# A change to a kernel

A Trainium2 kernel in raw Bass. Each change is traced through the code before it is run; then its result is given, and at the end why.

## The inputs

From the reference program:

~~~python
D_MODEL = 1024
BATCH = 1
SEQ = 512
DEPTH = 2
N_MIXERS = 2
N_RET_LAYERS = (DEPTH + 1) // 2
N_DIFF_LAYERS = DEPTH // 2
RMS_EPS = 1e-6
RET_HEADS = 4
RET_DK = D_MODEL // RET_HEADS
RET_DV = 2 * RET_DK
RET_CHUNK = 128
ROPE_BASE = 10000.0
RET_IN = 2 * RET_HEADS * RET_DK + 2 * RET_HEADS * RET_DV
DIFF_HEADS = 8
DIFF_DH = D_MODEL // (2 * DIFF_HEADS)
DIFF_DV = 2 * DIFF_DH
DIFF_IN = 4 * DIFF_HEADS * DIFF_DH + DIFF_HEADS * DIFF_DV
Q_BLOCK = 128
NEG_BIG = -1e30
REL_BUCKETS = 32
REL_MAX_EXACT = REL_BUCKETS // 2
REL_MAX_DIST = 128
D_FF = -(-8 * D_MODEL // (3 * 256)) * 256
kernel_name = "hybrid_retention_diffattn_sandwich"
_drawn_inputs = setup_inputs
def setup_inputs(seed: int = 0) -> dict:
    key = jax.random.key(seed)
    ks = jax.random.split(key, 12)
    f32 = jnp.float32
    nrm = jax.random.normal
    return {
        "x": nrm(ks[0], (BATCH, SEQ, D_MODEL), f32),
        "norm_gains": 1.0 + 0.05 * nrm(ks[1], (DEPTH, 4, D_MODEL), f32),
        "ret_w_in": nrm(ks[2], (N_RET_LAYERS, D_MODEL, RET_IN), f32) * D_MODEL ** -0.5,
        "ret_w_out": nrm(ks[3], (N_RET_LAYERS, RET_HEADS * RET_DV, D_MODEL), f32)
                     * (RET_HEADS * RET_DV) ** -0.5,
        "diff_w_in": nrm(ks[4], (N_DIFF_LAYERS, D_MODEL, DIFF_IN), f32) * D_MODEL ** -0.5,
        "diff_w_out": nrm(ks[5], (N_DIFF_LAYERS, DIFF_HEADS * DIFF_DV, D_MODEL), f32)
                      * (DIFF_HEADS * DIFF_DV) ** -0.5,
        "diff_lambda": 0.1 * nrm(ks[6], (N_DIFF_LAYERS, 4, DIFF_DH), f32),
        "diff_subln": 1.0 + 0.05 * nrm(ks[7], (N_DIFF_LAYERS, DIFF_DV), f32),
        "rel_bias_table": 0.5 * nrm(ks[8], (REL_BUCKETS, DIFF_HEADS), f32),
        "ffn_w_gate": nrm(ks[9], (DEPTH, D_MODEL, D_FF), f32) * D_MODEL ** -0.5,
        "ffn_w_up": nrm(ks[10], (DEPTH, D_MODEL, D_FF), f32) * D_MODEL ** -0.5,
        "ffn_w_down": nrm(ks[11], (DEPTH, D_FF, D_MODEL), f32) * D_FF ** -0.5,
    }
def setup_inputs(seed=0):
    import zlib
    import numpy as np
    out = dict(_drawn_inputs(seed))
    spreads = {}
    factors = {}
    for name, (base, spread) in spreads.items():
        noise = np.random.default_rng([zlib.crc32(name.encode()), seed]).standard_normal(out[name].shape)
        drawn = base * np.exp(spread * noise) if base else spread * noise
        out[name] = __import__('jax').numpy.asarray(drawn.astype(out[name].dtype))
    for name, factor in factors.items():
        out[name] = (out[name] * factor).astype(out[name].dtype)
    return out
~~~

## The kernel

This version passes the check below. Parts that the changes do not touch are left out, as marked.

~~~python
from contextlib import ExitStack
import concourse.bass as bass
import numpy as np
from concourse import mybir
F32 = mybir.dt.float32
F32R = mybir.dt.float32r
BF16 = mybir.dt.bfloat16
ACT = mybir.ActivationFunctionType
ALU = mybir.AluOpType
AX_X = mybir.AxisListType.X
P = 128
S = 512
D = 1024
ST = S // P
KT = D // P
EPS = 1e-6
BANK = 512
RET_HEADS = 4
RET_DK = D // RET_HEADS
RET_DV = 2 * RET_DK
DIFF_HEADS = 8
DIFF_DH = D // (2 * DIFF_HEADS)
# ... lines 23 to 28 left out
D_FF = -(-8 * D // (3 * 256)) * 256
# ... lines 30 to 36 left out
RETO_U = RET_N * RET_HEADS
RETO_N = RET_HEADS * RET_DV // (2 * P)
FFN_N = FT // 2
PLAIN = 2
GU_U = [RETO_U + RETO_N, 0]
DN_U = [GU_U[0] + 2 * PLAIN, 0]
DIFF_U = DN_U[0] + FFN_N
DIFF_N = 4
DIFFO_U = DIFF_U + DIFF_N * GROUPS
DIFFO_N = KT // 2
GU_U[1] = DIFFO_U + DIFFO_N
DN_U[1] = GU_U[1] + 2 * PLAIN
CLOSERS = [(RETO_U, RETO_N), (DN_U[0], FFN_N), (DIFFO_U, DIFFO_N), (DN_U[1], FFN_N)]
CLOSER_BASE = [sum(n for _, n in CLOSERS[:c]) for c in range(4)]
PRIME = 2
# ... lines 52 to 70 left out
def build(nc, A, out):
    bias_rows = nc.dram_tensor("bias_rows", (DIFF_HEADS, 640), F32, kind="Internal").ap()
    bias_tiles = nc.dram_tensor("bias_tiles", (DIFF_HEADS, P, S), F32, kind="Internal").ap()
    with ExitStack() as ctx:
        def sb(name, shape, dt=F32, within=ctx):
            return within.enter_context(nc.sbuf_tensor(name, shape, dt))
        def sem(name):
            return ctx.enter_context(nc.semaphore(name))
        x = sb("x", [P, ST, D])
# ... lines 80 to 86 left out
        g_pre = sb("g_pre", [P, D])
        tmp = sb("tmp", [P, 3, D])
        ident = sb("ident", [P, P])
        junk = sb("junk", [P, D], BF16)
        ssq = sb("ssq", [P, 16])
        rstd = sb("rstd", [P, 16])
# ... lines 93 to 101 left out
        g_post = sb("g_post", [P, D])
# ... lines 103 to 120 left out
            act_lo = [sb(f"act_lo{i}", [P, 2, S], F32R, ffn) for i in range(3)]
            t4_hi = sb("t4_hi", [P, HALF], F32R, ffn)
            t4_lo = sb("t4_lo", [P, HALF], F32R, ffn)
            mix = sb("mix", [P, 2, BANK], within=ffn)
        with ExitStack() as diff:
            oT = sb("oT", [P, KT, S], within=diff)
            q_hi = sb("q_hi", [P, GROUP, S], F32R, diff)
            q_lo = sb("q_lo", [P, GROUP, S], F32R, diff)
            k_hi = sb("k_hi", [P, GROUP, S], F32R, diff)
            k_lo = sb("k_lo", [P, GROUP, S], F32R, diff)
            v_parts = sb("v_parts", [P, ST, GROUP, 2, DIFF_DV], F32R, diff)
            o_n = [sb(f"o_n{j}", [P, ST, P], within=diff) for j in range(GROUP)]
            nbias = [sb(f"nbias{j}", [P, S], within=diff) for j in range(GROUP)]
            sb("under_spare", [P, 2 * UNIT], within=diff)
            aT_hi = sb("aT_hi", [P, PACKED], F32R, diff)
            aT_lo = sb("aT_lo", [P, PACKED], F32R, diff)
            lg0 = sb("lg0", [P, 2, PACKED], within=diff)
        act_parts = [*zip(act_hi, act_lo), (q_hi, q_lo), (k_hi, k_lo)]
        lg = [lg0[:], tmp[:].rearrange("p a d -> p (a d)")[:, 0:2 * PACKED].rearrange("p (i n) -> p i n", i=2)]
        ps = ctx.enter_context(nc.psum_tensor("ps", [P, 8 * BANK], F32))
        def bank(b, n=1):
            return ps[:, b * BANK:(b + n) * BANK]
        def scores(t, i):
            at = 4 * BANK + 256 * i if t == 1 else 2 * BANK * i + OFF[t] - 256
            return ps[:, at:at + (t + 1) * P]
        turned_maps = ps[:, 4 * BANK + 256:7 * BANK]
        oT_bank = (5, 6)
        last_oT_bank = (4, 6)
        o_bank = (1, 5)
        q_bank, k_bank, v_bank = (7, 0), (0, 7), (5, 6)
        raw_in = [sem(f"raw_in{i}") for i in range(2)]
        w_hi_made = sem("w_hi_made")
        w_split = sem("w_split")
        w_used = sem("w_used")
        first_in = sem("first_in")
        first_hi_made = sem("first_hi_made")
        first_split = sem("first_split")
        w_pool = sem("w_pool")
        a_hi_made = sem("a_hi_made")
        a_split = sem("a_split")
        x_in = [sem(f"x_in{t}") for t in range(ST)]
        const_in = sem("const_in")
        cs_in = sem("cs_in")
        gpre_in = sem("gpre_in")
        gpost_in = sem("gpost_in")
        rel_in = sem("rel_in")
        lam_in = sem("lam_in")
        decay_in = sem("decay_in")
        nbias_in = [sem(f"nbias_in{j}") for j in range(GROUP)]
        bias_stored = sem("bias_stored")
        bias_spread = sem("bias_spread")
        out_done = sem("out_done")
        set_up = sem("set_up")
        bias_mm = sem("bias_mm")
        bias_cp = sem("bias_cp")
        warm = sem("warm")
        lam_sum = sem("lam_sum")
        lam_exp = sem("lam_exp")
        lam_made = sem("lam_made")
        row_done = sem("row_done")
# ... lines 181 to 187 stand in the diff
        pre_rstd = sem("pre_rstd")
        pre_scaled = sem("pre_scaled")
        pre_turned = sem("pre_turned")
        h_hi_made = sem("h_hi_made")
        h_split = sem("h_split")
        rot_mul = sem("rot_mul")
        rot_made = sem("rot_made")
        qk_hi_made = sem("qk_hi_made")
        qk_split = sem("qk_split")
        inner_mm = sem("inner_mm")
        inner_made = sem("inner_made")
        inner_hi_made = sem("inner_hi_made")
        inner_split = sem("inner_split")
        rv_row = sem("rv_row")
        rv_hi_made = sem("rv_hi_made")
        rv_split = sem("rv_split")
        ret_mm = sem("ret_mm")
        ret_ssq = sem("ret_ssq")
        ret_ms = sem("ret_ms")
        ret_rstd = sem("ret_rstd")
        gate_row = sem("gate_row")
        gate_made = sem("gate_made")
        y_made = sem("y_made")
        y_turned = sem("y_turned")
        yT_made = sem("yT_made")
        q_tile = sem("q_tile")
        k_tile = sem("k_tile")
        v_half = sem("v_half")
        q_hi_made = sem("q_hi_made")
        q_split = sem("q_split")
        k_hi_made = sem("k_hi_made")
        k_split = sem("k_split")
        v_hi_made = sem("v_hi_made")
        v_split = sem("v_split")
        qk_mm = sem("qk_mm")
        shared_bank = sem("shared_bank")
        inputs_seen = sem("inputs_seen")
        lg_made = sem("lg_made")
        exp_made = sem("exp_made")
        recip_made = sem("recip_made")
        lam_scaled = sem("lam_scaled")
        e1_scaled = sem("e1_scaled")
        attn_made = sem("attn_made")
        a_turned = sem("a_turned")
        aT_hi_made = sem("aT_hi_made")
        aT_split = sem("aT_split")
        o_mm = sem("o_mm")
        o_summed = sem("o_summed")
        o_sq = sem("o_sq")
        o_ssq = sem("o_ssq")
        o_ms = sem("o_ms")
        o_rstd = sem("o_rstd")
        o_normed = sem("o_normed")
        o_turned = sem("o_turned")
        oT_made = sem("oT_made")
        piece_in = [sem(f"piece_in{i}") for i in range(6)]
        s_made = sem("s_made")
        s_hi_made = sem("s_hi_made")
        s_split = sem("s_split")
# ... lines 247 to 268 left out
        def turned_rows(c, t):
            b = 2 * (t % 2) if c == 0 else 2 * t
            return bank(b, 2).rearrange("p (k s) -> p k s", k=KT)
        def v_rows(t, last=False):
            b = 7 if last and t >= 2 else v_bank[t // 2]
            return bank(b)[:, 256 * (t % 2):256 * (t % 2) + 256]
        def two_rows(half, last=False):
            return bank(7 if last and half else v_bank[half]).rearrange("p (t j n) -> p t j n", t=2, j=GROUP)
        def o_part(j, part):
            return bank(o_bank[j], 2).rearrange("p (t a d) -> p t a d", t=ST, a=2)[:, :, part, :]
# ... lines 279 to 284 left out
        flat_tmp = tmp[:].rearrange("p a d -> p (a d)")
        p1 = flat_tmp[:, 2 * D:2 * D + BANK]
        c12 = flat_tmp[:, 2 * D + BANK:3 * D]
# ... lines 288 to 335 left out
        def last_slots(c):
            a, b = (CLOSERS[c][0] + CLOSERS[c][1] - 1) % 2, (CLOSERS[c][0] + CLOSERS[c][1]) % 2
            return (b, 2, a, b) if c == 1 else (2, b, a, 2)
        def closing_steps(c, step, eng):
            n = CLOSERS[c][1]
            pairs = (n - 4) // 2
            step(0, 0)
            if pairs:
                with eng.Fori(0, pairs) as i:
                    for j in (1, 2):
                        step(2 * i + j, j)
            for i in range(1 + 2 * pairs, n - 3):
                step(i, i)
        block = ctx.enter_context(nc.Block())
        @block.sync
        def _(sp):
            def load(u, slot, src):
                sp.wait_ge(w_split, u - 1 + PRIME)
                k, n = src.shape[1], src.shape[2]
                dst = raw[slot][:, 0:k * n].rearrange("p (k n) -> p k n", k=k)
                sp.dma_start(dst, src).then_inc(raw_in[slot], 16)
            def decay_of(h):
                sp.dma_start(decay[:], A["decay"][:, bass.ds(h * PACKED, PACKED)]).then_inc(decay_in, 16)
            def ret_columns(first, h, n, j=None):
                tiles = slice(0, KT) if j is None else slice(4 * j, 4 * j + 4)
                return ret_in_w[:, tiles, bass.ds(h * n + first, n)]
            def ret_units(h):
                u = 1 + RET_N * h
                load(u, 1, ret_columns(0, h, RET_DK))
                load(u + 1, 0, ret_columns(D, h, RET_DK))
                load(u + 2, 1, ret_columns(2 * D, h, RET_DV, 1))
                load(u + 3, 0, ret_columns(4 * D, h, RET_DV, 0))
                load(u + 4, 1, ret_columns(4 * D, h, RET_DV, 1))
            for t in range(ST):
                sp.dma_start(x[:, t, :], A["x"][0, t * P:(t + 1) * P, :]).then_inc(x_in[t], 16)
                if t == 0:
                    sp.dma_start(g_pre[:], spread(A["norm_gains"][0][0], D)).then_inc(gpre_in, 16)
                    sp.dma_start(ident[:], A["ident"]).then_inc(const_in, 16)
                if t == 1:
                    first = ret_columns(2 * D, 0, RET_DV, 0)
                    for half, done in enumerate((first_in, raw_in[0])):
                        dst = raw[0][:, half * HALF:(half + 1) * HALF].rearrange("p (k n) -> p k n", k=2)
                        sp.dma_start(dst, first[:, 2 * half:2 * half + 2, :]).then_inc(done, 16)
            sp.wait_ge(w_split, PRIME)
            with sp.Fori(0, RET_HEADS - 1) as h:
                ret_units(h)
                load(6 * h + 6, 0, ret_columns(2 * D, h + 1, RET_DV, 0))
                sp.wait_ge(inner_made, h + 1)
                decay_of(h + 1)
            ret_units(RET_HEADS - 1)
            def closing(c):
                u0, n = CLOSERS[c]
                def step(i, par):
                    load(u0 + i, (u0 + par) % 2, close_w[c][:, bass.ds(2 * i, 2), :])
                if c % 2:
                    sp.wait_ge(t_made, SUMS.at(c // 2, FFN_N - 1, "T3"))
                    sp.wait_ge(form_split, LOWS.at(c // 2, FFN_N - 1, "B11"))
                load(u0, u0 % 2, close_w[c][:, 0:2, :])
                if c % 2:
                    sp.wait_ge(form_split, LOWS.at(c // 2, FFN_N - 1, "T4"))
# ... lines 396 to 402 stand in the diff
                if c < 3:
                    nxt = A["norm_gains"][(c + 1) // 2][2 * ((c + 1) % 2)]
                    sp.dma_start(g_pre[:], spread(nxt, D)).then_inc(gpre_in, 16)
                def but_first(i, par):
                    if not (isinstance(i, int) and i == 0):
                        step(i, par)
                closing_steps(c, but_first, sp)
                for i in range(n - 3, n):
                    step(i, i)
            def load_piece(l, n, f):
                p = 4 * (n - PLAIN) + BLOCKS.index(f)
                if p < 2:
                    sp.wait_ge(pre_turned, ST * (2 * l + 2))
                    sp.wait_ge(x_added, ST * (2 * l + 1))
                elif p < 6:
                    sp.wait_ge(w_split, GU_U[l] + p // 2 + 2 + PRIME)
                else:
                    m, old = PLAIN + (p - 6) // 4, BLOCKS[(p - 6) % 4]
                    sp.wait_ge(t_made, SUMS.at(l, m, {"B11": "T1", "B12": "T3", "B22": "T3", "B21": "T4"}[old]))
                    if old != "B12":
                        sp.wait_ge(form_split, LOWS.at(l, m, old))
                w = (gate_w, up_w)[f[2] == "2"][l]
                k = 4 * (f[1] == "2")
                sp.dma_start(quarter(piece(l, n, f)), w[:, k:k + 4, n * 256:(n + 1) * 256]).then_inc(piece_sem(n, f), 16)
            def gate_up(l):
                for i in range(PLAIN):
                    u = GU_U[l] + 2 * i
                    load(u, GU_U[l] % 2, gate_w[l][:, :, i * 256:(i + 1) * 256])
                    load(u + 1, (GU_U[l] + 1) % 2, up_w[l][:, :, i * 256:(i + 1) * 256])
                for n in SEVEN:
                    for f in BLOCKS:
                        load_piece(l, n, f)
            s0, s1 = DIFF_U % 2, (DIFF_U + 1) % 2
            def load_qk(u, g):
                load(u, s0, diff_in_w[:, :, bass.ds(g * 256, 256)])
                load(u + 1, s1, diff_in_w[:, :, bass.ds(g * 256 + D, 256)])
            def load_v(u, g):
                for j in range(2):
                    load(u + j, (s0, s1)[j], diff_in_w[:, 4 * j:4 * j + 4, bass.ds(g * 256 + 2 * D, 256)])
            def bias_tile(head, j):
                src = bias_tiles[bass.ds(head, 1)].rearrange("a p s -> (a p) s")
                sp.dma_start(nbias[j][:], src).then_inc(nbias_in[j], 16)
            closing(0)
            gate_up(0)
            closing(1)
            sp.wait_ge(hid1_made, seventh(0, FFN_N - 1))
            sp.wait_ge(bias_spread, 16)
            for j in range(GROUP):
                bias_tile(j, j)
            load_qk(DIFF_U, 0)
            with sp.Fori(0, GROUPS - 1) as g:
                u = DIFF_U + 2 + DIFF_N * g
                load_v(u, g)
                load_qk(u + 2, g + 1)
                for j in range(GROUP):
                    sp.wait_ge(lg_made, 16 * g + 8 * j + 8)
                    bias_tile(2 * g + 2 + j, j)
            load_v(DIFFO_U - 2, GROUPS - 1)
            closing(2)
            gate_up(1)
            closing(3)
            for t in range(ST - 1):
                sp.wait_ge(x_added, 3 * ST + t + 1)
                sp.dma_start(out[0, t * P:(t + 1) * P, :], x[:, t, :]).then_inc(out_done, 16)
            for half in range(2):
                cols = slice(half * D // 2, (half + 1) * D // 2)
                sp.wait_ge(x_added, 4 * ST + half)
                sp.dma_start(out[0, S - P:S, cols], x[:, ST - 1, cols]).then_inc(out_done, 16)
            sp.wait_ge(out_done, 16 * (ST + 1))
        @block.gpsimd
        def _(pool):
# ... lines 474 to 476 left out
            def rsqrt(mean_sq, ms_sem, ms_n, out_ap, done, cols):
                nc.gpsimd.tensor_tensor(out_ap, mean_sq, eps[:, 0:cols], ALU.add).then_inc(ms_sem, 1)
                pool.wait_ge(ms_sem, ms_n)
                nc.gpsimd.tensor_tensor(out_ap, out_ap, expo[:, 0:cols], ALU.pow).then_inc(done, 1)
            def pre(c, t):
                pool.wait_ge(pre_ssq, ST * c + t + 1)
                rsqrt(ssq[:, 4 + t:5 + t], pre_ms, ST * c + t + 1, rstd[:, 4 + t:5 + t], pre_rstd, 1)
            def post(c, t):
                pool.wait_ge(post_ssq, ST * c + t + 1)
                rsqrt(ssq[:, t:t + 1], post_ms, ST * c + t + 1, rstd[:, t:t + 1], post_rstd, 1)
            def boundary(c):
# ... lines 488 to 496 left out
                u = CLOSERS[c][0] + CLOSERS[c][1] + 1
# ... lines 498 to 506 left out
            with pool.Fori(0, RET_HEADS) as h:
                pool.wait_ge(ret_ssq, ST * h + ST)
                rsqrt(ssq[:, 8:12], ret_ms, h + 1, rstd[:, 8:12], ret_rstd, ST)
            boundary(0)
            boundary(1)
            def scale_second(head, j):
                pool.wait_ge(lam_scaled, head + 1)
                for t in range(ST):
                    e1 = lg[j][:, 1, OFF[t]:OFF[t] + (t + 1) * P]
                    nc.gpsimd.tensor_tensor(e1, e1, stat[j][:, 20 + t:21 + t].to_broadcast([P, (t + 1) * P]),
                                            ALU.mult).then_inc(e1_scaled, 1)
# ... lines 518 to 528 left out
        def _(act):
            act.dma_start(rel[0:BUCKETS, :], A["rel_bias_table"]).then_inc(rel_in, 16)
            act.dma_start(tmp[0:BUCKETS + 1, 0, 0:640], A["buckets"]).then_inc(rel_in, 16)
            lam_tile = tmp[:, 1, 640:640 + 4 * DIFF_DH]
            act.wait_ge(set_up, 3)
            nc.scalar.activation(lam[:, 6:7], expo[:, 0:1], ACT.Square).then_inc(warm, 1)
            def prep(u, slot, high=None, used=None, size=UNIT):
                act.wait_ge(w_used, (u - 1 if used is None else used) + PRIME)
# ... lines 537 to 546 left out
            def pre_square(c, t):
                if c == 0:
                    act.wait_ge(x_in[t], 16)
                else:
                    act.wait_ge(x_added, ST * (c - 1) + t + 1)
                before = [(pre_ssq, ST * c + t)]
                if c:
                    before.append((post_ssq, ST * (c - 1) + (2, 2, 3, 4)[t]))
# ... lines 555 to 559 left out
            def post_square(c, t):
                if t < ST - 1:
                    act.wait_ge(row_done, (ST - 1) * c + t + 1)
                else:
                    act.wait_ge(w_used, CLOSERS[c][0] + CLOSERS[c][1] + PRIME)
                before = [(post_ssq, ST * c + t)]
                if c < 3:
                    before.append((pre_ssq, ST * (c + 1) + (0, 0, 2, 3)[t]))
                mean_square(bank(2 * t, 2), t, post_ssq, before)
            def boundary(c):
                nxt = CLOSERS[c][0] + CLOSERS[c][1]
# ... lines 571 to 594 left out
            def closing(c):
                u0, n = CLOSERS[c]
# ... lines 597 to 610 left out
            def form_high(l, n, f):
                if n > PLAIN:
                    act.wait_ge(form_used, USED.at(l, n - 1, f))
                else:
                    done = {"B11": 3, "T2": 3, "T1": 4, "T3": 4, "B21": 2, "B22": 2, "T4": 0}[f]
                    act.wait_ge(w_used, GU_U[l] + done + PRIME)
# ... lines 617 to 623 left out
            def left_high(l, f):
                act.wait_ge(s_made, S_SUMS.at(l, 0, f))
                if f == "S3":
                    act.wait_ge(w_used, GU_U[l] + 2 * PLAIN + PRIME)
                nc.scalar.activation(left(f)[0], left_sum(f), ACT.Copy).then_inc(s_hi_made, 1)
            def plain_silu(l, i):
                act.wait_ge(w_used, GU_U[l] + 2 * i + 1 + PRIME)
                act.wait_ge(hid_made, 1 + PLAIN * l + i)
                nc.scalar.activation(sil[:], bank(4 * i, 2).rearrange("p (a s) -> p a s", a=2), ACT.Silu)\
                    .then_inc(sil_made, 1)
            def copy_p1(l, n):
# ... lines 635 to 637 left out
                nc.scalar.activation(p1, bank(quarter_bank(n, "a")), ACT.Copy).then_inc(p1_copied, 1)
            def first_silu(l, n):
# ... lines 640 to 644 left out
                nc.scalar.activation(sil1, bank(quarter_bank(n, "a")), ACT.Silu).then_inc(sil1_made, 1)
# ... lines 646 to 699 left out
            act.dma_start(bias_rows, tmp[0:DIFF_HEADS, 1, 0:640]).then_inc(bias_stored, 16)
# ... lines 701 to 703 left out
            def ret_head(h, last=False):
                u = 1 + RET_N * h
                for j in range(2):
                    prep(u + 1 + j, j)
                    act.wait_ge(rot_made, 2 * h + 1 + j)
                    nc.scalar.activation(qk_hi[:, 2 * j:2 * j + 2, :], tmp[:, 0, :].rearrange("p (a s) -> p a s", a=2),
                                         ACT.Copy).then_inc(qk_hi_made, 1)
                prep(u + 3, 0)
                for t in range(ST):
                    if t < ST - 1:
                        act.wait_ge(rv_row, (ST - 1) * h + t + 1)
                    else:
                        act.wait_ge(w_used, u + 3 + PRIME)
                    nc.scalar.activation(rv_hi[:, t, :], bank(4 + t), ACT.Copy).then_inc(rv_hi_made, 1)
                prep(u + 4, 1)
                act.wait_ge(inner_made, h + 1)
                nc.scalar.activation(in_hi[:], tmp[:].rearrange("p a d -> p (a d)")[:, 0:PACKED],
                                     ACT.Copy).then_inc(inner_hi_made, 1)
                prep(u + 5, 0)
                for t in range(ST):
                    act.wait_ge(ret_mm, ST * h + t + 1)
                    mean_square(bank(t), 8 + t, ret_ssq, [(ret_ssq, ST * h + t)] if t else [])
                if last:
                    a_high(0, 0, RETO_U % 2)
                for t in range(ST):
                    if t < ST - 1:
                        act.wait_ge(gate_row, (ST - 1) * h + t + 1)
                    else:
                        act.wait_ge(w_used, u + 5 + PRIME)
                    nc.scalar.activation(gated[:, t, :], bank(4 + t), ACT.Silu).then_inc(gate_made, 1)
                if not last:
                    prep(u + 6, 1)
                for t in range(ST):
                    act.wait_ge(y_turned, ST * h + t + 1)
                    nc.scalar.activation(yT[:, bass.ds(4 * h, 4), t * P:(t + 1) * P],
                                         bank(t).rearrange("p (a s) -> p a s", a=4), ACT.Copy).then_inc(yT_made, 1)
# ... lines 740 to 748 left out
            def q_high(j, b):
                nc.scalar.activation(q_hi[:, j, :], bank(b), ACT.Copy, scale=-(DIFF_DH ** -0.5)).then_inc(q_hi_made, 1)
            def k_high(j, b):
                nc.scalar.activation(k_hi[:, j, :], bank(b), ACT.Copy).then_inc(k_hi_made, 1)
# ... lines 753 to 766 left out
            def oT_copy(head, j, b):
                act.wait_ge(o_turned, head + 1)
                nc.scalar.activation(oT[:, bass.ds(head, 1), :].rearrange("p a s -> p (a s)"), bank(b), ACT.Copy,
# ... lines 770 to 774 left out
            act.wait_ge(w_used, DIFF_U + 1 + PRIME)
# ... lines 776 to 780 left out
            act.wait_ge(w_used, DIFF_U + 2 + PRIME)
            k_high(1, 3)
            with act.Fori(0, GROUPS - 1) as g:
# ... lines 784 to 790 left out
                act.wait_ge(w_used, u + 2 + PRIME)
# ... lines 792 to 796 left out
                act.wait_ge(w_used, u + 3 + PRIME)
# ... lines 798 to 800 left out
                prep_v(u + 4, u + 2)
                act.wait_ge(k_tile, g + 2)
                k_high(0, k_bank[0])
                o_square(head + 1, 1)
                act.wait_ge(w_used, u + 4 + PRIME)
                k_high(1, k_bank[1])
                for j in range(GROUP):
                    oT_copy(head + j, j, oT_bank[j])
            g, head, u = GROUPS - 1, DIFF_HEADS - GROUP, DIFFO_U - 2
            prep(DIFFO_U, s0, used=u)
            exps(head, 0)
            act.wait_ge(v_half, g + 1)
            v_high(0)
            prep(DIFFO_U + 1, s1, used=u)
            act.wait_ge(qk_mm, head + 2)
            a_high(2, 0, 3)
            exps(head + 1, 1)
            act.wait_ge(w_used, u + 2 + PRIME)
            v_high(1, last=True)
            aT_high(head)
            a_high(2, 1, 4)
            prep(DIFFO_U + 2, s0, spare_hi[:], used=DIFFO_U)
            o_square(head, 0)
            aT_high(head + 1)
            oT_copy(head, 0, last_oT_bank[0])
            o_square(head + 1, 1)
            a_high(2, 2, 2)
            oT_copy(head + 1, 1, last_oT_bank[1])
            prep(DIFFO_U + 3, s1, w_hi[s0][:], used=DIFFO_U + 1)
            a_high(2, 3, 0)
            boundary(2)
            gate_up(1)
            closing(3)
        @block.vector
        def _(dve):
            nc.vector.memset(rel[BUCKETS:BUCKETS + 1, :], MASKED).then_inc(set_up, 1)
            dve.sem_inc(w_split, PRIME)
            dve.sem_inc(w_used, PRIME)
            dve.sem_inc(hid_made, 1)
            dve.sem_inc(yT_made, ST)
            dve.sem_inc(oT_made, 1)
            def low(out_ap, whole, high, done):
                nc.vector.tensor_tensor(out_ap, whole, high.bitcast(F32), ALU.subtract).then_inc(done, 1)
            def prep(u, slot, place=None):
                high, rest = weight_parts(slot if place is None else place)
                dve.wait_ge(w_hi_made, u + 1)
                low(rest, raw[slot][:], high, w_split)
            def pre_scale(c, t):
                dve.wait_ge(pre_rstd, ST * c + t + 1)
                if t == 0:
                    dve.wait_ge(gpre_in, 16 * (c + 1))
                if c == 0 and t >= 1:
                    dve.wait_ge(pre_turned, t)
                if c and t == 1:
                    dve.wait_ge(x_added, ST * (c - 1) + 1)
                if c and t == 2:
                    dve.wait_ge(pre_turned, ST * c + 1)
                nc.vector.scalar_tensor_tensor(out=tmp[:, pre_place(c, t), :], in0=x[:, t, :], scalar=rstd[:, 4 + t:5 + t],
                                               in1=g_pre[:], op0=ALU.mult, op1=ALU.mult).then_inc(pre_scaled, 1)
            def pre_low(c, t):
# ... lines 861 to 891 stand in the diff
                pre_scale(c + 1, 0)
# ... lines 893 to 906 stand in the diff
                pre_low(c + 1, 2)
                pre_low(c + 1, 3)
            def a_low(c, i, slot):
                src = (yT, hidden, oT, hidden)[c]
                dve.wait_ge(a_hi_made, CLOSER_BASE[c] + i + 1)
                high, rest = act_parts[slot]
                low(rest[:], src[:, bass.ds(2 * i, 2), :], high[:], a_split)
            def closing(c):
                u0, n = CLOSERS[c]
                def step(i, par):
                    prep(u0 + i + 1, (u0 + par + 1) % 2)
                    if c % 2 and isinstance(i, int) and i == 0:
                        make_c21(c // 2, FFN_N - 1)
                    a_low(c, i + 1, (u0 + par + 1) % 2)
                    if c % 2 and isinstance(i, int) and i == 0:
                        second_hidden(c // 2, FFN_N - 1)
                closing_steps(c, step, dve)
                slots = last_slots(c)
                a_low(c, n - 2, 2)
                prep(u0 + n - 2, (u0 + n) % 2, slots[0])
                prep(u0 + n - 1, (u0 + n - 1) % 2, slots[1])
                a_low(c, n - 1, (u0 + n) % 2)
                boundary(c)
            def plain_hidden(l, i):
                dve.wait_ge(sil_made, PLAIN * l + i + 1)
                dve.wait_ge(w_used, GU_U[l] + 2 * i + 2 + PRIME)
                nc.vector.tensor_tensor(hidden[:, 2 * i:2 * i + 2, :], sil[:],
                                        bank(4 * i + 2, 2).rearrange("p (a s) -> p a s", a=2), ALU.mult).then_inc(hid_made, 1)
            def whole_left(f):
                hi, lo = left(f)
                nc.vector.tensor_tensor(left_sum(f), hi.bitcast(F32), lo.bitcast(F32), ALU.add).then_inc(s_made, 1)
            def left_add(l, f, a, b, op):
                for x in (a, b):
                    dve.wait_ge(s_made, S_SUMS.at(l, 0, x))
                nc.vector.tensor_tensor(left_sum(f), left_sum(a), left_sum(b), op).then_inc(s_made, 1)
            def left_low(l, f):
                dve.wait_ge(s_hi_made, S_PARTS.at(l, 0, f))
                hi, lo = left(f)
                low(lo, left_sum(f), hi, s_split)
            def weight_sum(l, n, f):
                a, b = {"T1": ("B12", "B11"), "T2": ("B22", "T1"), "T4": ("B21", "T2"), "T3": ("B22", "B12")}[f]
                for x in (a, b):
                    if x[0] == "B":
                        dve.wait_ge(piece_sem(n, x), piece_count(l, n, x))
                    else:
                        dve.wait_ge(t_made, SUMS.at(l, n, x))
                if n > PLAIN and f != "T4":
                    dve.wait_ge(form_used, USED.at(l, n - 1, f))
                whole_a, whole_b = (piece(l, n, x) if x[0] == "B" else form_sum(l, n, x) for x in (a, b))
                nc.vector.tensor_tensor(form_sum(l, n, f), whole_a, whole_b, ALU.subtract).then_inc(t_made, 1)
            def form_low(l, n, f):
                dve.wait_ge(form_hi_made, HIGHS.at(l, n, f))
                hi, lo = form(l, f)
                low(lo, piece(l, n, f) if f[0] == "B" else form_sum(l, n, f), hi, form_split)
            def make_u2(l, n):
                dve.wait_ge(p1_copied, seventh(l, n))
                if seventh(l, n) > 1:
                    dve.wait_ge(hid2_made, seventh(l, n) - 1)
                dve.wait_ge(form_used, USED.at(l, n, "T2"))
                nc.vector.tensor_tensor(u2, bank(quarter_bank(n, "b")), p1, ALU.add).then_inc(u2_made, 1)
            def make_u4(l, n):
                dve.wait_ge(u2_made, seventh(l, n))
                dve.wait_ge(form_used, USED.at(l, n, "T1"))
                nc.vector.tensor_tensor(u4, bank(quarter_bank(n, "c")), u2, ALU.add).then_inc(u4_made, 1)
            def make_c22(l, n):
                dve.wait_ge(u4_made, seventh(l, n))
                dve.wait_ge(form_used, USED.at(l, n, "T3"))
                nc.vector.tensor_tensor(u4, bank(quarter_bank(n, "d")), u4, ALU.add).then_inc(c22_made, 1)
            def make_c12(l, n):
# ... lines 976 to 978 left out
                nc.vector.tensor_tensor(c12, bank(quarter_bank(n, "c")), u2, ALU.add).then_inc(c12_made, 1)
            def make_c21(l, n):
                dve.wait_ge(form_used, USED.at(l, n, "T4"))
                nc.vector.tensor_tensor(u2, bank(quarter_bank(n, "d")), u2, ALU.add).then_inc(c21_made, 1)
            def first_hidden(l, n):
                dve.wait_ge(c12_made, seventh(l, n))
                dve.wait_ge(sil1_made, seventh(l, n))
                nc.vector.tensor_tensor(hidden[:, 2 * n:2 * n + 2, 0:256], by_tile(sil1), by_tile(c12), ALU.mult)\
                    .then_inc(hid1_made, 1)
            def second_hidden(l, n):
                dve.wait_ge(c22_made, seventh(l, n))
                dve.wait_ge(sil2_made, seventh(l, n))
                nc.vector.tensor_tensor(hidden[:, 2 * n:2 * n + 2, 256:512], by_tile(u2), by_tile(u4), ALU.mult)\
                    .then_inc(hid2_made, 1)
            def gate_up(l):
                u = GU_U[l]
                prep(u + 2, u % 2)
                dve.wait_ge(w_used, u + PRIME)
# ... lines 997 to 1000 left out
                left_add(l, "S1", "A21", "A22", ALU.add)
# ... lines 1002 to 1059 left out
            nc.vector.tensor_copy(tmp[0:DIFF_HEADS, 1, 0:640], ps[0:DIFF_HEADS, 6 * BANK:6 * BANK + 640]).then_inc(bias_cp, 1)
# ... lines 1061 to 1063 left out
            lt = tmp[:, 1, 640:640 + 4 * DIFF_DH]
            for i in range(2):
                a, b = lt[:, 128 * i:128 * i + 64], lt[:, 128 * i + 64:128 * i + 128]
                nc.vector.tensor_tensor_reduce(out=junk[:, 64 * i:64 * i + 64],
                                               in0=a, in1=b, scale=1.0, scalar=0.0,
                                               op0=ALU.mult, op1=ALU.add, accum_out=lam[:, i:i + 1]).then_inc(lam_sum, 1)
            dve.wait_ge(lam_exp, 1)
            nc.vector.tensor_tensor(lam[:, 4:5], lam[:, 3:4], lam[:, 2:3], ALU.subtract).then_inc(lam_made, 1)
            nc.vector.tensor_scalar(subg[:, 1:2], subg[:, 0:1], 1.0 - LAMBDA_INIT, None, ALU.mult).then_inc(lam_made, 1)
            dve.wait_ge(lam_made, 2)
            nc.vector.tensor_scalar(lam[:, 5:6], lam[:, 4:5], -LAMBDA_INIT, None, ALU.add).then_inc(lam_made, 1)
            dve.wait_ge(bias_stored, 16)
            dve.wait_ge(cs_in, 16)
            def ret_head(h, last=False):
                u = 1 + RET_N * h
                ac = tmp[:, 0, :].rearrange("p (a s) -> p a s", a=2)
                bd = tmp[:, 1, :].rearrange("p (a s) -> p a s", a=2)
                for j in range(2):
                    prep(u + 1 + j, j)
                    dve.wait_ge(w_used, u + 1 + j + PRIME)
                    if j:
                        dve.wait_ge(qk_split, 2 * h + 1)
                    x1, x2 = bank(2 * j), bank(2 * j + 1)
                    nc.vector.tensor_tensor(ac[:, 0, :], x1, cs[:, 0, :], ALU.mult)
                    nc.vector.tensor_tensor(bd[:, 0, :], x2, cs[:, 1, :], ALU.mult)
                    nc.vector.tensor_tensor(ac[:, 1, :], x1, cs[:, 1, :], ALU.mult)
                    nc.vector.tensor_tensor(bd[:, 1, :], x2, cs[:, 0, :], ALU.mult).then_inc(rot_mul, 1)
                    dve.wait_ge(rot_mul, 2 * h + 1 + j)
                    nc.vector.tensor_tensor(ac[:, 0, :], ac[:, 0, :], bd[:, 0, :], ALU.subtract)
                    nc.vector.tensor_tensor(ac[:, 1, :], ac[:, 1, :], bd[:, 1, :], ALU.add).then_inc(rot_made, 1)
# ... lines 1094 to 1096 left out
                for t in range(ST):
                    dve.wait_ge(rv_hi_made, ST * h + t + 1)
                    low(rv_lo[:, t, :], bank(4 + t), rv_hi[:, t, :], rv_split)
# ... lines 1100 to 1102 left out
                inner = tmp[:].rearrange("p a d -> p (a d)")[:, 0:PACKED]
                nc.vector.tensor_tensor(inner, ps[:, 0:PACKED], decay[:], ALU.mult).then_inc(inner_made, 1)
# ... lines 1105 to 1110 left out
                for t in range(ST):
                    dve.wait_ge(gate_made, ST * h + t + 1)
                    nc.vector.scalar_tensor_tensor(out=gated[:, t, :], in0=bank(t), scalar=rstd[:, 8 + t:9 + t],
                                                   in1=gated[:, t, :], op0=ALU.mult, op1=ALU.mult).then_inc(y_made, 1)
# ... lines 1115 to 1122 left out
            def q_low(head, j, b):
                dve.wait_ge(q_hi_made, head + 1)
                nc.vector.scalar_tensor_tensor(out=q_lo[:, j, :], in0=bank(b), scalar=-(DIFF_DH ** -0.5),
                                               in1=q_hi[:, j, :].bitcast(F32), op0=ALU.mult,
                                               op1=ALU.subtract).then_inc(q_split, 1)
            def k_low(head, j, b):
                dve.wait_ge(k_hi_made, head + 1)
                low(k_lo[:, j, :], bank(b), k_hi[:, j, :], k_split)
            def v_low(g, half, last=False):
                dve.wait_ge(v_hi_made, 2 * g + half + 1)
                at = slice(2 * half, 2 * half + 2)
                low(v_parts[:, at, :, 1, :], two_rows(half, last), v_parts[:, at, :, 0, :], v_split)
            def logits(head, j):
# ... lines 1136 to 1139 left out
                for n, (t, i) in enumerate(ORDER):
                    w = (t + 1) * P
                    nc.vector.tensor_tensor_reduce(out=lg[j][:, i, OFF[t]:OFF[t] + w], in0=scores(t, i),
                                                   in1=nbias[j][:, S - w:S], scale=1.0, scalar=3e38,
                                                   op0=ALU.add, op1=ALU.min,
                                                   accum_out=stat[j][:, 4 * i + t:4 * i + t + 1]).then_inc(lg_made, 1)
            def over_sums(head, j):
# ... lines 1147 to 1151 left out
                nc.vector.tensor_scalar(st[:, 20:24], st[:, 20:24], lam[:, 5:6], None, ALU.mult).then_inc(lam_scaled, 1)
            def attn(head, j):
                for t in range(ST):
# ... lines 1155 to 1157 left out
                    nc.vector.scalar_tensor_tensor(out=e0, in0=e0, scalar=stat[j][:, 16 + t:17 + t], in1=e1,
                                                   op0=ALU.mult, op1=ALU.add).then_inc(attn_made, 1)
# ... lines 1160 to 1162 left out
            def o_sum(head, j):
                dve.wait_ge(o_mm, head + 1)
                parts = bank(o_bank[j], 2).rearrange("p (t a d) -> p t d a", t=ST, a=2)
                nc.vector.tensor_reduce(o_n[j][:], parts, AX_X, ALU.add).then_inc(o_summed, 1)
            def o_norm(head, j):
                st = stat[j]
                dve.wait_ge(o_sq, head + 1)
                nc.vector.tensor_reduce(st[:, 24:28], o_part(j, 0), AX_X, ALU.add).then_inc(o_ssq, 1)
                dve.wait_ge(o_rstd, head + 1)
                nc.vector.tensor_tensor(o_n[j][:], o_n[j][:],
                                        st[:, 28:32].unsqueeze(2).to_broadcast([P, ST, P]), ALU.mult)\
                    .then_inc(o_normed, 1)
            s0, s1 = DIFF_U % 2, (DIFF_U + 1) % 2
            def prep_v(u):
                for j, at in enumerate((slice(0, HALF), slice(HALF, UNIT))):
# ... lines 1178 to 1235 left out
        def _(pe):
# ... lines 1237 to 1240 left out
            def column_tile(w, m, out_bank, cols=slice(0, S)):
                wh, wl = (x.rearrange("p (k n) -> p k n", k=KT)[:, :, m * P:(m + 1) * P] for x in w)
                for k in range(KT):
                    mm = three(bank(out_bank)[:, cols], wh[:, k, :], wl[:, k, :], h_hi[:, k, cols], h_lo[:, k, cols],
                               k == 0, k == KT - 1)
                return mm
            def columns(u, slot, banks):
                pe.wait_ge(w_split, u + 1 + PRIME)
                for m in range(2):
                    mm = column_tile(weight_parts(slot), m, banks[m])
                mm.then_inc(w_used, 1)
            def row_tile(w, t, tiles, out_ap, n, first, between=None):
                wh, wl = (x.rearrange("p (k n) -> p k n", k=tiles) for x in w)
                at = slice(t * P, (t + 1) * P)
# ... lines 1255 to 1260 left out
            def ret_rows(u, slot, half, before=None, row_sem=None):
                pe.wait_ge(w_split, u + 1 + PRIME)
                for t in range(ST):
                    if before:
                        before(t)
                    mm = row_tile(weight_parts(slot), t, 4, bank(4 + t), RET_DV, 4 * half)
                    if row_sem is not None and t < ST - 1:
                        mm.then_inc(row_sem, 1)
                mm.then_inc(w_used, 1)
            def turn_rows(c, t):
# ... lines 1271 to 1274 left out
                for k in range(KT):
                    mm = nc.tensor.transpose(rows[:, k, :], tmp[:, pre_place(c, t), k * P:(k + 1) * P], ident[:])
                mm.then_inc(pre_turned, 1)
            def bank_part(weights, acts, b, k, start, stop):
                at, cols = slice(b // 2 * P, (b // 2 + 1) * P), slice(b % 2 * BANK, (b % 2 + 1) * BANK)
                wh, wl = (w.rearrange("p (k n) -> p k n", k=2) for w in weights)
                return three(bank(b), acts[0][:, k, at], acts[1][:, k, at], wh[:, k, cols], wl[:, k, cols], start, stop)
# ... lines 1282 to 1287 left out
            def ready(c, i):
                pe.wait_ge(w_split, CLOSERS[c][0] + i + 1 + PRIME)
                pe.wait_ge(a_split, CLOSER_BASE[c] + i + 1)
            def closing(c, order, between):
                u0 = CLOSERS[c][0]
                def step(i, par):
# ... lines 1294 to 1300 left out
                    mm.then_inc(w_used, 1)
                closing_steps(c, step, pe)
                last_rows(c, LAST_ROWS)
            def last_rows(c, rows):
                u0, n = CLOSERS[c]
                slots = last_slots(c)
                places = ((slots[2], slots[2]), (slots[0], 2), (slots[1], (u0 + n) % 2 if c != 2 else 0))
                for m, t in rows:
# ... lines 1309 to 1315 left out
                    if t == ST - 1:
                        mm.then_inc(w_used, 1)
                    elif m == 2:
                        mm.then_inc(row_done, 1)
            def after_closing(c):
                u = CLOSERS[c][0] + CLOSERS[c][1]
                for half in range(2):
                    cols = slice(half * 256, half * 256 + 256)
                    pe.wait_ge(h_split, ST * (c + 1) + 2 * half + 2)
                    for j in range(2):
                        pe.wait_ge(w_split, u + j + 1 + PRIME)
                        for m in range(2):
                            mm = column_tile(weight_parts(last_slots(c)[2 + j]), m, 2 * j + m, cols)
# ... lines 1329 to 1333 left out
                        if half:
                            mm.then_inc(w_used, 1)
            def product(l, n, f, name, start, stop):
# ... lines 1337 to 1341 left out
                for m in range(2):
                    cols = slice(m * P, (m + 1) * P)
                    for k in range(4):
                        mm = three(bank(quarter_bank(n, name))[:, m * 256:(m + 1) * 256], hi[:, k, cols], lo[:, k, cols],
# ... lines 1346 to 1378 left out
            for at, n in ((0, BANK), (BANK, 640 - BANK)):
                mm = nc.tensor.matmul(ps[0:DIFF_HEADS, 6 * BANK + at:6 * BANK + at + n], rel[:],
                                      tmp[0:BUCKETS + 1, 0, at:at + n], start=True, stop=True)
# ... lines 1382 to 1387 left out
            for t in range(ST):
                first_rows(t)
                mm = row_tile(weight_parts(0), t, 4, bank(4 + t), RET_DV, 0,
                              between=lambda k: pe.wait_ge(w_split, 1 + PRIME) if (t, k) == (0, 2) else None)
                if t < 2:
                    turn_rows(0, 2 + t)
            mm.then_inc(w_used, 1)
            def turn_y(h):
                for t in range(ST):
                    pe.wait_ge(y_made, ST * h + t + 1)
                    for a in range(4):
                        mm = nc.tensor.transpose(bank(t)[:, a * P:(a + 1) * P], gated[:, t, a * P:(a + 1) * P], ident[:])
                    mm.then_inc(y_turned, 1)
            def ret_head(h, last=False):
# ... lines 1402 to 1407 left out
                for m in (0, 1, 3, 2):
                    n = (ST - m) * P
                    at = RET_OFF[ST - 1 - m]
                    for d in range(2):
                        ks = slice(m * P, (m + 1) * P)
# ... lines 1413 to 1417 left out
                for t in range(ST):
                    for m in range(t + 1):
                        at = RET_OFF[ST - 1 - m] + (t - m) * P
                        mm = three(bank(t), in_hi[:, at:at + P], in_lo[:, at:at + P], rv_hi[:, m, :], rv_lo[:, m, :],
# ... lines 1422 to 1453 left out
            def attention_scores(head, j):
                pe.wait_ge(q_split, head + 1)
                pe.wait_ge(k_split, head + 1)
                for n, pair in enumerate(PAIRS):
                    if n == len(PAIRS) - 1:
                        pe.wait_ge(shared_bank, head + 1)
                    for part in range(3):
                        for t, i in pair:
                            d = slice(DIFF_DH * i, DIFF_DH * (i + 1))
# ... lines 1463 to 1468 left out
            def turn_maps(head, j):
                for t in range(ST):
                    pe.wait_ge(attn_made, ST * head + t + 1)
                    for k in range(t + 1):
                        at = slice(OFF[t] + k * P, OFF[t] + (k + 1) * P)
                        mm = nc.tensor.transpose(turned_maps[:, at], lg[j][:, 0, at], ident[:])
                mm.then_inc(a_turned, 1)
            def attention_out(head, j):
                pe.wait_ge(aT_split, head + 1)
                for t in range(ST):
                    o = bank(o_bank[j], 2)[:, t * 2 * P:(t + 1) * 2 * P]
                    for k in range(t + 1):
                        at = slice(OFF[t] + k * P, OFF[t] + (k + 1) * P)
# ... lines 1482 to 1485 left out
            def turn_o(head, j, b):
                pe.wait_ge(o_normed, head + 1)
                for t in range(ST):
                    mm = nc.tensor.transpose(bank(b)[:, t * P:(t + 1) * P], o_n[j][:, t, :], ident[:])
# ... lines 1490 to 1497 left out
            with pe.Fori(0, GROUPS - 1) as g:
# ... lines 1499 to 1502 left out
                pe.wait_ge(w_split, u + 2 + PRIME)
                v_tiles(0).then_inc(v_half, 1)
                v_tiles(1).then_inc(w_used, 2)
                pe.wait_ge(lg_made, 8 * head + 8)
                attention_scores(head + 1, 1)
                pe.wait_ge(w_split, u + 3 + PRIME)
# ... lines 1509 to 1512 left out
                column_tile(weight_parts(s0), 1, q_bank[1]).then_inc(w_used, 1)
                attention_out(head, 0)
                turn_maps(head + 1, 1)
                pe.wait_ge(w_split, u + 4 + PRIME)
# ... lines 1517 to 1519 left out
                column_tile(weight_parts(s1), 1, k_bank[1]).then_inc(w_used, 1)
# ... lines 1521 to 1526 left out
            pe.wait_ge(w_split, u + 2 + PRIME)
# ... lines 1528 to 1530 left out
            v_tiles(1, last=True).then_inc(w_used, 2)
# ... lines 1532 to 1554 left out
            ahead(0, (6,)).then_inc(w_used, 1)
            last_rows(2, [(1, 0), (1, 1), (2, 0), (2, 1)])
            ahead(1, (4, 5, 6)).then_inc(w_used, 1)
# ... lines 1558 to 1561 left out
POST_PLACE = (0, 1, 1, 0)
# ... lines 1563 to 1592 left out
def kernel(**inputs):
# ... lines 1594 to 1601 left out
    out = nc.dram_tensor("out", (1, S, D), F32, kind="ExternalOutput").ap()
# ... lines 1603 to 1605 left out
~~~

## The check

Each version is built for the chip and then run in the instruction-level simulator with its race detector on. The run must end, and the outputs must be finite and agree with the reference within bounds. A version can fail by a data race, a semaphore race, a deadlock, NaN or inf, wrong values, a read of memory that it has not written, or a refusal by the build. The simulator fills memory that was never written with NaN and refuses most reads of bytes that still belong to an earlier tile. The race detector takes semaphore waits and drains, with what follows from them, as order. Queue order serves between TensorE's matmuls and transposes, except in the row-tile case below; on another engine it does not order a compute instruction's write after an earlier compute instruction's read, whatever the distance. It also counts as data races, when nothing orders them, two engines on one PSUM bank and 32-partition quadrant, reads included; two matmuls from different row tiles of one tiling mode into one bank and quadrant; and two Pool instructions in which different Q7 cores both read or both write the same 16 partitions, the cores being counted from each operand's start partition. A wait on an engine's compute instruction covers its earlier compute instructions. Most reads of SBUF or PSUM bytes last written under another tensor's name are refused, padding included.

## Change 1, to the kernel above

~~~diff
--- before.py
+++ after.py
@@ -181,7 +181,7 @@
         post_ssq = sem("post_ssq")
         post_ms = sem("post_ms")
         post_rstd = sem("post_rstd")
-        post_scaled = sem("post_scaled")
+        post_gained = sem("post_gained")
         x_added = sem("x_added")
         pre_ssq = sem("pre_ssq")
         pre_ms = sem("pre_ms")
@@ -396,7 +396,7 @@
                 gain = A["norm_gains"][c // 2]
                 sp.wait_ge(pre_scaled, ST * (c + 1))
                 if c:
-                    sp.wait_ge(post_scaled, ST * c)
+                    sp.wait_ge(post_gained, ST * c)
                 else:
                     sp.wait_ge(qk_split, 2 * RET_HEADS)
                 sp.dma_start(g_post[:], spread(gain[2 * (c % 2) + 1], D)).then_inc(gpost_in, 16)
@@ -861,31 +861,36 @@
                 dve.wait_ge(h_hi_made, ST * c + t + 1)
                 low(h_lo[:, :, t * P:(t + 1) * P], turned_rows(c, t),
                     h_hi[:, :, t * P:(t + 1) * P], h_split)
-            def post_scale(c, t):
-                dve.wait_ge(post_rstd, ST * c + t + 1)
+            def post_gain(c, t):
+                if t < ST - 1:
+                    dve.wait_ge(row_done, (ST - 1) * c + t + 1)
+                else:
+                    dve.wait_ge(w_used, CLOSERS[c][0] + CLOSERS[c][1] + PRIME)
                 if t == 0:
                     dve.wait_ge(gpost_in, 16 * (c + 1))
                 if t >= 2:
                     dve.wait_ge(x_added, ST * c + t)
                 if t == 3 and c < 3:
                     dve.wait_ge(pre_turned, ST * (c + 1) + 2)
-                nc.vector.scalar_tensor_tensor(out=tmp[:, POST_PLACE[t], :], in0=bank(2 * t, 2),
-                                               scalar=rstd[:, t:t + 1], in1=g_post[:],
-                                               op0=ALU.mult, op1=ALU.mult).then_inc(post_scaled, 1)
+                nc.vector.tensor_tensor(tmp[:, POST_PLACE[t], :], bank(2 * t, 2), g_post[:], ALU.mult).then_inc(post_gained, 1)
             def post_add(c, t):
-                dve.wait_ge(post_scaled, ST * c + t + 1)
+                dve.wait_ge(post_gained, ST * c + t + 1)
+                dve.wait_ge(post_rstd, ST * c + t + 1)
                 dve.wait_ge(x_added, ST * c + t)
-                if (c, t) == (3, ST - 1):
-                    for cols in (slice(0, D // 2), slice(D // 2, D)):
-                        nc.vector.tensor_tensor(x[:, t, cols], x[:, t, cols], tmp[:, POST_PLACE[t], cols], ALU.add)\
-                            .then_inc(x_added, 1)
-                    return
-                nc.vector.tensor_tensor(x[:, t, :], x[:, t, :], tmp[:, POST_PLACE[t], :], ALU.add).then_inc(x_added, 1)
+                parts = (slice(0, D // 2), slice(D // 2, D)) if (c, t) == (3, ST - 1) else (slice(0, D),)
+                for cols in parts:
+                    nc.vector.scalar_tensor_tensor(out=x[:, t, cols], in0=tmp[:, POST_PLACE[t], cols],
+                                                   scalar=rstd[:, t:t + 1], in1=x[:, t, cols],
+                                                   op0=ALU.mult, op1=ALU.add).then_inc(x_added, 1)
             def boundary(c):
-                for t in range(2 if c < 3 else ST):
-                    post_scale(c, t)
-                    post_add(c, t)
+                post_gain(c, 0)
+                post_gain(c, 1)
+                post_add(c, 0)
+                post_add(c, 1)
                 if c == 3:
+                    for t in (2, 3):
+                        post_gain(c, t)
+                        post_add(c, t)
                     return
                 nxt = CLOSERS[c][0] + CLOSERS[c][1]
                 slots = last_slots(c)
@@ -893,14 +898,14 @@
                 pre_scale(c + 1, 1)
                 prep(nxt, nxt % 2, slots[2])
                 pre_low(c + 1, 0)
-                post_scale(c, 2)
+                post_gain(c, 2)
                 pre_low(c + 1, 1)
                 post_add(c, 2)
                 dve.wait_ge(w_hi_made, nxt + 2)
                 dve.wait_ge(w_pool, c + 1)
                 high, rest = weight_parts(slots[3])
                 low(rest[:, HALF:UNIT], raw[(nxt + 1) % 2][:, HALF:UNIT], high[:, HALF:UNIT], w_split)
-                post_scale(c, 3)
+                post_gain(c, 3)
                 post_add(c, 3)
                 pre_scale(c + 1, 2)
                 pre_scale(c + 1, 3)
~~~

### Trace

1. The hunks, in order.
- Hunk 1: semaphore `post_scaled` is renamed `post_gained`.
- Hunk 2: the SP wait before the `g_post` reload uses `post_gained`, at the same count `ST * c`.
- Hunk 3a: `post_scale` becomes `post_gain`. The wait on `post_rstd` is removed and waits on `row_done` or `w_used` are added. The op is now a `tensor_tensor` of `bank(2 * t, 2)` and `g_post` into `tmp[:, POST_PLACE[t], :]`.
- Hunk 3b: `post_add` gains the `post_rstd` wait and becomes a `scalar_tensor_tensor` on `tmp`, `rstd[:, t:t + 1]` and `x`.
- Hunk 3c: `boundary` runs gain 0, gain 1, add 0, add 1. For c = 3 it then runs gain and add for t = 2, 3.
- Hunk 4: two calls are renamed to `post_gain(c, 2)` and `post_gain(c, 3)`.

2. Counts on `post_gained`. There is one increment per gain and four per boundary, in order t = 0..3, all from VectorE. SP waits for 4, 8 and 12 at c = 1, 2, 3. Those are the last reads of `g_post` in the previous boundary. `post_add` waits for 4c + t + 1, which is exactly its own gain. One engine increments, so each value has one meaning.

3. Values and legality. The old result is x + (bank · rstd) · g. The new result is (bank · g) · rstd + x, which is the same product with fp32 rounding in another order. `post_gain` has one PSUM input of 1024 fp32 over two banks, as `bank(2 * t, 2)` gives, and one SBUF input. `post_add` has two SBUF inputs and an SBUF pointer scalar, all starting at partition 0. No new allocation is made. Nothing here invites a refusal.

4. Does `post_gain` read the bank only after TensorE finishes? `last_rows` increments `row_done` at `m == 2` for t < 3, and `w_used` for `t == ST - 1`. The new waits are 3c + t + 1 on `row_done`, which gives 1, 2, 3 for c = 0 and 10, 11, 12 for c = 3. For t = 3 the wait is `CLOSERS[c][0] + CLOSERS[c][1] + PRIME` on `w_used`. ScalarE's `post_square` waits on the same values for the same banks. The increments sit on the matmuls, and matmuls complete in program order, so the write is ordered before the read.

5. What went with the removed wait? The old chain had three links.
- ScalarE runs `mean_square(bank(2 * t, 2), t, post_ssq, before)`.
- Pool runs `pool.wait_ge(post_ssq, ST * c + t + 1)`, then `rsqrt`, which increments `post_rstd`.
- VectorE runs `dve.wait_ge(post_rstd, ST * c + t + 1)`, then reads `bank(2 * t, 2)`.

The body of `mean_square` is left out. Its call passes the bank pair and `post_ssq`, and Pool reads `ssq[:, t:t + 1]` after that semaphore. So the chain put the ScalarE read of banks 2t and 2t + 1 before the VectorE read of them.

6. Does anything order the two reads now? Take c = 0, t = 0, banks 0 and 1.
- ScalarE waits for `row_done` >= 1. The list `before` holds `(post_ssq, 0)` and `(pre_ssq, 4)`. Both are increments from ScalarE's own square ops, with no VectorE gain behind them.
- VectorE waits for `row_done` >= 1 and `gpost_in` >= 16. The `g_post` DMA follows `pre_scaled` >= 4 and `qk_split` >= 8, which are both earlier than the closing matmuls' end and have no `post_square` behind them.
- Earlier VectorE waits in `closing` are on `w_hi_made` and `a_hi_made`. These come from ScalarE ops that feed the last matmuls, so they precede `row_done` = 1 and `post_square(0, 0)`.

No printed line makes ScalarE wait on `post_gained`; the name occurs only on SP and in `post_add`. So both engines are released by the same `row_done` value and read banks 0 and 1 on all 128 partitions with no order. The Trainium skill, "PSUM — Partial Sum Buffer", states that a ScalarE read against a VectorE read on one bank and quadrant is a collision. The check counts two engines on one bank and quadrant as a data race, reads included.

7. The other trips.
- t = 1, banks 2 and 3: `post_gain(c, 1)` comes before `post_add(c, 0)` and waits only on `row_done` >= 3c + 2. It has no edge to `post_square(c, 1)`.
- t = 2, banks 4 and 5: the wait `x_added` >= 4c + 2 brings in `post_rstd` >= 4c + 2, which covers the squares for t = 0 and 1 only. For c < 3, `pre_low(c + 1, 0)` waits on `h_hi_made`. Whether that ScalarE op comes after `post_square(c, 2)` is decided in ScalarE's `boundary`, whose lines are left out.
- c = 3, t = 3, banks 6 and 7: VectorE waits on `w_used` and `x_added` >= 15. That covers `post_rstd` >= 15, the square for t = 2. The square for t = 3 gives 16 and stays unordered.

The fault repeats at every boundary and first arises at c = 0, t = 0.

8. Can the reordering deadlock? Gain 1 now comes before add 0, so VectorE needs `row_done` >= 3c + 2 before `x_added` reaches 4c + 1. A cycle needs TensorE to wait on `x_added` or a descendant of it before row t = 1 finishes. The waits inside `last_rows` and the value of `LAST_ROWS` are left out. The printed call `last_rows(2, [(1, 0), (1, 1), (2, 0), (2, 1)])` finishes rows 0 and 1 back to back, and no printed TensorE line waits on `x_added`. The printed lines show no cycle.

9. `tmp` slots, with `POST_PLACE = (0, 1, 1, 0)`. Gains 0 and 1 write slots 0 and 1, so gain 1 does not overwrite what add 0 reads. Gain 2 writes slot 1 after `x_added` >= 4c + 2, which is add 1's read. Gain 3 writes slot 0 after `x_added` >= 4c + 3, and for c < 3 after `pre_turned` >= 4(c + 1) + 2. For earlier users of slots 0 and 1, `row_done` still places the write after the closing matmuls. The definition of `pre_place` is left out.

10. `rstd` and `x`. `post_add` reads `rstd[:, t]` after `post_rstd` >= 4c + t + 1, so Pool writes it first. Pool rewrites that column at c + 1 after `post_ssq`. That follows the next closing's matmuls, which follow `pre_scale(c + 1, t)`, a later VectorE instruction than `post_add(c, t)`, so its semaphore covers the read. `x_added` counts are unchanged: 15 after (3, 2), then 16 and 17 for the halves, matching SP's `4 * ST + half`. One more loss appears: TensorE writes that reuse a bank are covered for the ScalarE read through `post_add`, which still holds the `post_rstd` wait before `pre_scale` follows.

11. Weighing. Counts, values and operand rules close in steps 2 to 4, 9 and 10. A deadlock is not shown by printed lines. The missing order between `post_square(0, 0)` on ScalarE and `post_gain(0, 0)` on VectorE holds on every schedule, since no semaphore links them. It is met at the first boundary. The forecast is a data race, a PSUM bank conflict on banks 0 and 1.

Verdict before the run: it fails with a data race (chance of passing: 3 in 100).

### Result

The version failed with a data race.

~~~text
PsumBankConflict: PSUM bank conflict (core 0): DVE READ(ps) and the earlier Activation READ(ps) both use PSUM bank 0, partitions 0-31, and nothing orders them: the earlier instruction is Activation instruction #136 and engine DVE is only synchronized with Activation instructions through #135.
Prior Instruction I-1091 : ACT Activation wait:S[pre_ssq]>=4 out=[dt.bfloat16@junk_set:[[1024, 128], [1, 1024]], dt.float32@ssq_set:[[16, 128], [1, 1]]] in=[dt.float32@ps_set:[[4096, 128], [1, 1024]], 0, 0.03125, 0] func=ActivationFunctionType.Square  update:S[post_ssq]++1
Current Instruction I-2438 : DVE TensorTensor wait:S[gpost_in]>=16 out=[dt.float32@tmp_set:[[3072, 128], [1, 1024]]] in=[dt.float32@ps_set:[[4096, 128], [1, 1024]], dt.float32@g_post_set:[[1024, 128], [1, 1024]]] op=AluOpType.mult  update:S[post_gained]++1
~~~

## Trying a fix

Step 6 found this fault: Activation #136, the Square reading `ps` from bank 0, and the DVE TensorTensor of `post_gain(0, 0)` share bank 0, partitions 0-31, while DVE is synchronized only through #135. Waiting on `post_ssq` orders every gain after its own square.

~~~diff
--- before.py
+++ after.py
@@ -863,8 +863,5 @@
                     h_hi[:, :, t * P:(t + 1) * P], h_split)
             def post_gain(c, t):
-                if t < ST - 1:
-                    dve.wait_ge(row_done, (ST - 1) * c + t + 1)
-                else:
-                    dve.wait_ge(w_used, CLOSERS[c][0] + CLOSERS[c][1] + PRIME)
+                dve.wait_ge(post_ssq, ST * c + t + 1)
                 if t == 0:
                     dve.wait_ge(gpost_in, 16 * (c + 1))
~~~

The square increments `post_ssq` after waiting for the row's matmuls, so one wait orders both the ScalarE read and the TensorE writes before the gain, for all four rows. The gain still need not wait for `post_rstd`. The new risk is a cycle at gain 1, now ahead of add 0; `post_square` for t = 1 asks only for `pre_ssq` of the previous boundary, so none appears. Left-out lines in ScalarE's `boundary` leave a small doubt. Chance of passing: 92 in 100.

The patched version passed the check.

The pass confirms that `post_gain`'s wait on `post_ssq` is enough order and that no deadlock follows; the patched version was not run on a chip. It cures the fault and gives up only the unsafe overlap of square and gain. The forecast's "asks only for `pre_ssq` of the previous boundary" is false: `post_square` for t = 1 also waits for `row_done` and lists `post_ssq`; c = 0 has no previous boundary, and c = 3 adds no `pre_ssq`.

## Why change 1 failed

Two engines may not access one PSUM bank and quadrant unordered, reads included: the check states it, and the Trainium skill, "PSUM — Partial Sum Buffer", agrees. Before the change `dve.wait_ge(post_rstd, ST * c + t + 1)` protected the read, through Pool's wait on `post_ssq`. By that page a chip raises `PSUM_COLLISION` when the reads overlap, and colliding readers mostly get wrong data, near the edge of the overlap even without the error (not run here).

The trace in hindsight. Step 6 decided it. Its "the name occurs only on SP and in `post_add`" is false: `post_gain` also increments `post_gained`; only the waits stand in those two places. Step 5 inferred the left-out body of `mean_square`; the message confirms that it reads `ps` and increments `post_ssq`. Step 8's deadlock doubt rested on left-out lines; the patched version keeps gain 1 before add 0, and it ends. Step 7's conflicts for t = 1 and for (3, 3) were not run by themselves; t = 2 rested on left-out lines only for c < 3, since the printed lines leave (3, 2) unordered as well. The patch's wait covers all of them. Step 10 called bank reuse a "loss" yet closed it; it is no second fault.

To carry over. When a wait is moved off an instruction that reads or writes PSUM, list what that wait ordered through its chain, not only the matmul. If another engine reads or writes the same bank and quadrant, look for an order between the two accesses, by a semaphore or a chain of them; a wait of both on the same producer count gives none.
